# A change to a kernel

A Trainium2 kernel in Tile. Each change is traced through the code before it is run; then its result is given, and at the end why.

## The inputs

From the reference program:

~~~python
D_MODEL = 1024
BATCH = 1
SEQ = 1024
DEPTH = 1
PLE_DIM = 256
D_RG = D_MODEL // 2
RG_BLOCKS = 8
RG_BLOCK = D_RG // RG_BLOCKS
CONV_WIDTH = 4
RG_C = 8.0
D_HG = D_MODEL // 2
HG_HEAD_DIM = 128
HG_HEADS = D_HG // HG_HEAD_DIM
HG_CHUNK = 64
D_MIX = D_RG + D_HG
D_IN = 2 * D_RG + 4 * D_HG
EPS = 1e-6
DEPTH_2 = 2
CHUNK = 64
Q_BLOCK = 128
N_A = DEPTH_2 // 2
N_B = DEPTH_2 - N_A
ALPHA = (2.0 * DEPTH_2) ** 0.25
BETA = (8.0 * DEPTH_2) ** -0.25
A_HEAD_DIM = 64
A_HEADS = D_MODEL // A_HEAD_DIM
LORA_W = 64
LORA_A = 64
LORA_G = 128
GN_EPS = 64e-5
B_HEAD_DIM = 64
B_HEADS = D_MODEL // (2 * B_HEAD_DIM)
SUBLN_EPS = 1e-5
REL_BUCKETS = 32
REL_MAX_DIST = 128
D_FF = 4 * D_MODEL
LN_EPS = 1e-5
_drawn_inputs = setup_inputs
def setup_inputs(seed=0):
    out = dict(first_inputs(seed))
    for name, value in second_inputs(seed + 1).items():
        if name != "x":
            out[name + "_2"] = value
    return out
def setup_inputs(seed=0):
    import zlib
    import numpy as np
    out = dict(_drawn_inputs(seed))
    spreads = {}
    factors = {'rg_ba': 8.0,
     'rg_bx': 7.06,
     'hg_lb': 8.0,
     'ple_norm_w': 3.186,
     'b_ple_gate': 3.121,
     'a_w1_2': 8.0,
     'a_w2_2': 8.0,
     'a_a0_2': 7.095,
     'a_k_k_2': 6.255,
     'a_k_a_2': 5.414,
     'a_lnx_g_2': 5.913,
     'a_lnx_b_2': 8.0,
     'b_subln_g_2': 5.21}
    for name, (base, spread) in spreads.items():
        noise = np.random.default_rng([zlib.crc32(name.encode()), seed]).standard_normal(out[name].shape)
        drawn = base * np.exp(spread * noise) if base else spread * noise
        out[name] = __import__('jax').numpy.asarray(drawn.astype(out[name].dtype))
    for name, factor in factors.items():
        out[name] = (out[name] * factor).astype(out[name].dtype)
    return out
~~~

## The kernel

This version passes the check below. Parts that the changes do not touch are left out, as marked.

~~~python
import math
from contextlib import ExitStack
import concourse.bass as bass
from concourse import mybir
F32 = mybir.dt.float32
F32R = mybir.dt.float32r
I32 = mybir.dt.int32
AF = mybir.ActivationFunctionType
ALU = mybir.AluOpType
AX = mybir.AxisListType
PSUM = bass.MemoryType.PSUM
DRAM = bass.MemoryType.DRAM
P = 128
T = 1024
D = 1024
# ... lines 16 to 26 left out
def cols(j):
    return slice(j * P, j * P + P)
def half(h):
    return slice(h * H2, h * H2 + H2)
class Net:
# ... lines 32 to 35 left out
    def pool(self, ctx, name, bufs, side="left", space=None):
        kw = {} if space is None else {"space": space}
        if space is not DRAM:
            kw["reuse_waits"] = "tile"
        if space is None:
            kw["side"] = side
        return ctx.enter_context(self.tc.tile_pool(name=name, bufs=bufs, **kw))
# ... lines 43 to 66 left out
    def unit(self, wp, src, r0, nk, colstarts, width):
# ... lines 68 to 73 left out
        for i, c in enumerate(colstarts):
            for k0 in range(0, nk, kk):
# ... lines 76 to 78 left out
                s = slice(i * width, (i + 1) * width)
# ... lines 80 to 83 left out
        n = len(ks)
        for i, k in enumerate(ks):
            ah, al = wl(k)
            bh, bl = xr(k)
            nc.tensor.matmul(out=ps, lhsT=ah, rhs=bh, start=first and i == 0, stop=False)
            nc.tensor.matmul(out=ps, lhsT=ah, rhs=bl, start=False, stop=False)
            nc.tensor.matmul(out=ps, lhsT=al, rhs=bh, start=False, stop=last and i == n - 1)
    def transp(self, out, in_):
        p = in_.shape[0]
        b = in_.base_partition() if callable(in_.base_partition) else in_.base_partition
        self.nc.tensor.transpose(out, in_, self.ident[b : b + p, b : b + p])
    def tok_to_feat(self, pp, src, put):
        for g in range(2):
            ps = pp.tile([P, 512], F32, tag="ax", name="psT", bufs=self.axb)
            for i in range(4):
                self.transp(ps[:, cols(i)], src[:, cols(4 * g + i)])
            put(g, ps.rearrange("p (a b) -> p a b", a=4))
    def setup(self):
        nc, t, cp = self.nc, self.t, self.cp
        c = cp.tile([P, t["c_cst"].shape[1]], F32, name="cst")
        nc.scalar.dma_start(out=c, in_=t["c_cst"])
        self.ident = c[:, 0:128]
        self.glam = c[:, 128:256]
        self.wkvm = c[:, 256:384]
        self.bones = c[:, 384:512]
        self.sel2 = c[:, 512:514]
        self.epsc = c[:, 514:515]
        self.scan = c[:, 516:1028]
        rows1 = [("conv_w", 16), ("conv_b", 4), ("rg_ba", 4), ("rg_bx", 4), ("rg_lambda", 4), ("hg_lb", 8), ("hg_norm_w", 1)]
        rows2 = [("a_mu_2", 48), ("a_w0_2", 8), ("a_a0_2", 8), ("a_k_k_2", 8), ("a_k_a_2", 8), ("a_r_k_2", 8)]
        self.vec = {}
        with ExitStack() as ctx:
            sp = self.pool(ctx, "vs", 1)
            pp = self.pool(ctx, "vp", 2, space=PSUM)
            for i, rows in enumerate((rows1, rows2)):
                r = sp.tile([P, P], F32, name=f"vr{i}")
                nr = sum(n for _, n in rows)
                o = 0
                for name, n in rows:
                    a = t[name]
                    fl = a.rearrange(" ".join("abcd"[: len(a.shape)]) + " -> (" + " ".join("abcd"[: len(a.shape)]) + ")")
                    nc.gpsimd.dma_start(out=r[o : o + n, :], in_=fl.rearrange("(r p) -> r p", p=P))
                    o += n
                ps = pp.tile([P, P], F32, name="vps")
                self.transp(ps[:, :nr], r[:nr, :])
                v = cp.tile([P, nr], F32, name=f"vec{i}")
                nc.scalar.copy(out=v, in_=ps[:, :nr])
                o = 0
                for name, n in rows:
                    self.vec[name] = v[:, o : o + n]
                    o += n
    def stage1(self, yh, yl):
        nc, t = self.nc, self.t
        with ExitStack() as ctx:
            up = self.pool(ctx, "u", 1)
            uh = up.tile([P, NK, T], F32R, name="uh")
            ul = up.tile([P, NK, T], F32R, name="ul")
            wp = self.pool(ctx, "w1", 2)
            self.wraw = 2
            pp = self.pool(ctx, "ps1", 4, space=PSUM)
            with ExitStack() as c2:
                xp = self.pool(c2, "x1", 2)
                nw = self.rowvec(xp, t["norm_mix_w"][0], "nmw")
                for h in range(2):
                    ssq = xp.tile([P, 4], F32, name="ssq")
                    xs = []
                    for i in range(4):
                        m = 4 * h + i
                        x = xp.tile([P, D], F32, tag="x", name="x", bufs=4)
                        nc.sync.dma_start(out=x, in_=t["x"][0, m * P : m * P + P, :])
                        jk = xp.tile([P, D], F32, tag="junk", name="junk", bufs=1)
                        self.act(jk, x, AF.Square, accum_out=ssq[:, i : i + 1])
                        xs.append(x)
                    ms = xp.tile([P, 4], F32, name="ms")
                    self.ts(ms, ssq, 1.0 / D, ALU.mult, EPS, ALU.add)
                    rs = self.rsqrt(xp, ms, 4)
                    for i in range(4):
                        m = 4 * h + i
                        self.stt(xs[i], xs[i], rs[:, i : i + 1], nw, ALU.mult, ALU.mult)
                        def put(g, ps, m=m):
# ... lines 164 to 170 stand in the diff
                ("h", 0), ("h", 1), ("r", 0), ("h", 2), ("h", 3), ("r", 1),
            ]
            def colsof(u):
                if u[0] == "h":
                    return [1536 + u[1] * P, 1024 + u[1] * P, 2048 + u[1] * P, 2560 + u[1] * P]
                j = 2 * u[1]
                return [j * P, 512 + j * P, (j + 1) * P, 512 + (j + 1) * P]
            subs = []
            for u in units:
                for q, c in enumerate(colsof(u)):
                    subs.append((u, q, c))
            loaded = {}
            def load(i):
                if i < len(subs):
                    loaded[i] = self.unit(wp, t["w_in"][0], 0, NK, [subs[i][2]], P)
            load(0)
            load(1)
            load(2)
            st = {}
            for i, (u, part, c) in enumerate(subs):
                wh, wl = loaded.pop(i)
                pss = []
                for h in range(2):
                    ps = pp.tile([P, 512], F32, tag="mm", name="psmm")
                    self.mm3(
                        ps,
                        lambda k: (wh[:, k], wl[:, k]),
                        lambda k: (uh[:, k, half(h)], ul[:, k, half(h)]),
                        range(NK),
                    )
                    pss.append(ps)
                load(i + 3)
                if u[0] == "r":
                    j = 2 * u[1] + part // 2
                    if part % 2 == 0:
                        st = self.rg_x(wk, pp, j, pss)
                    else:
                        self.rg_g(wk, j, pss, st, yh, yl)
                elif part == 0:
                    st = self.gla_f(wk, pss)
                elif part == 1:
                    self.gla_q(wk, u[1], pss, st)
                elif part == 2:
                    self.gla_v(wk, pp, pss, st)
                else:
                    self.gla(wk, sm, pp, u[1], pss, st, yh, yl)
    def rg_setup(self, sm, gp):
        nc, t = self.nc, self.t
        lam = self.vec["rg_lambda"]
        cp = self.cp
        z = sm.tile([P, 4], F32, name="rga")
        e = sm.tile([P, 4], F32, name="rgb")
        p = sm.tile([P, 4], F32, name="rgc")
        self.ts(z, lam, -1.0, ALU.mult)
        self.tt(z, lam, z, ALU.max)
        self.act(e, z, AF.Exp, scale=-1.0)
        self.ts(z, e, 2.0, ALU.add)
        nc.vector.reciprocal(out=z, in_=z)
        self.tt(z, z, e, ALU.mult)
        self.tt(e, z, z, ALU.mult)
        terms = [2.0 / (2 * i + 1) for i in range(10)]
        nc.vector.memset(p, terms[-1])
        for c in terms[-2::-1]:
            self.tt(p, p, e, ALU.mult)
            self.ts(p, p, c, ALU.add)
        self.tt(p, p, z, ALU.mult)
        self.ts(z, lam, -1.0, ALU.mult, 0.0, ALU.max)
        self.tt(p, p, z, ALU.add)
        self.sp8 = cp.tile([P, 4], F32, name="sp8")
        self.nsp8 = cp.tile([P, 4], F32, name="nsp8")
        self.ts(self.sp8, p, 8.0, ALU.mult)
        self.ts(self.nsp8, p, -8.0, ALU.mult)
        hl = self.vec["hg_lb"]
        m = sm.tile([P, 4], F32, name="rgm")
        e0 = sm.tile([P, 8], F32, name="rge")
        self.tt(m, hl[:, 0:4], hl[:, 4:8], ALU.max)
        self.tt(e0[:, 0:4], hl[:, 0:4], m, ALU.subtract)
        self.tt(e0[:, 4:8], hl[:, 4:8], m, ALU.subtract)
        self.act(e0, e0, AF.Exp)
        self.lb = cp.tile([P, 4], F32, name="lb")
        self.oml = cp.tile([P, 4], F32, name="oml")
        self.tt(m, e0[:, 0:4], e0[:, 4:8], ALU.add)
        nc.vector.reciprocal(out=m, in_=m)
        self.tt(self.lb, e0[:, 0:4], m, ALU.mult)
        self.ts(self.oml, self.lb, -1.0, ALU.mult, 1.0, ALU.add)
        self.gw = {}
        for name in ("rg_wa", "rg_wx"):
            w = gp.tile([P, 4, P], F32, name=name)
            nc.gpsimd.memset(w, 0.0)
            for b in range(2):
                r = slice(64 * b, 64 * b + 64)
                nc.gpsimd.dma_start(
                    out=w[r, :, r], in_=t[name][0].rearrange("(j b) i o -> b i j o", b=2)[b]
                )
            self.gw[name] = w
    def rg_x(self, wk, pp, j, pss):
        nc = self.nc
        cw, cb = self.vec["conv_w"], self.vec["conv_b"]
        prev_x = None
        st = []
        for h in range(2):
            cx = wk.tile([P, 516], F32, tag="cx", name="cx", bufs=2)
            if h == 0:
                nc.vector.memset(cx[:, 0:4], 0.0)
            else:
# ... lines 276 to 282 stand in the diff
            pr = pp.tile([P, 512], F32, tag="ax", name="pr")
# ... lines 284 to 292 stand in the diff
        return st
    def rg_g(self, wk, j, pss, st, yh, yl):
# ... lines 295 to 311 stand in the diff
            as_.append(a)
        prev_h = None
        for h in range(2):
            (r, g), th, sg = st[h], ths[h], sgs[h]
            self.act(th, th, AF.Sqrt)
            if h == 0:
                nc.vector.memset(th[:, 0:1], 1.0)
            self.tt(g, g, th, ALU.mult)
            nc.vector.tensor_tensor_scan(
                out=r, data0=as_[h], data1=g, initial=0.0 if h == 0 else prev_h[:, 511:512], op0=ALU.mult, op1=ALU.add
            )
            prev_h = r
            self.tt(sg, r, sg, ALU.mult)
            self.split(yh[:, j, half(h)], yl[:, j, half(h)], sg)
    def gla_f(self, wk, pss):
# ... lines 327 to 333 stand in the diff
    def gla_q(self, wk, hd, pss, st):
        nc = self.nc
# ... lines 336 to 342 stand in the diff
        for s in st["s"]:
# ... lines 344 to 350 stand in the diff
            self.tt(qe, qe, s, ALU.mult)
            self.stt(ke, ke, self.oml[:, hd : hd + 1], b, ALU.mult, ALU.mult)
# ... lines 353 to 364 stand in the diff
        nc = self.nc
# ... lines 366 to 378 stand in the diff
            )
# ... lines 380 to 403 stand in the diff
                else:
                    self.stt(Sn, S, eb[:, 64 * c + 63 : 64 * c + 64], d, ALU.mult, ALU.add)
                S = Sn
            po = pp.tile([P, 512], F32, tag="ax", name="po")
            for m in range(4):
                o = po[:, cols(m)]
                nc.tensor.matmul(out=o, lhsT=sc[:, cols(m)], rhs=vk[:, cols(m)], start=True, stop=False, skip_group_check=True)
                for b in range(2):
                    s0 = states[2 * m + b]
                    if s0 is None:
# ... lines 414 to 420 stand in the diff
            self.ts(ss, ss, 1.0 / P, ALU.mult, EPS, ALU.add)
            rs = self.rsqrt(sm, ss, 4)
            self.tt(
                sq.rearrange("p (m n) -> p m n", m=4), po.rearrange("p (m n) -> p m n", m=4),
                rs.unsqueeze(2).to_broadcast([P, 4, P]), ALU.mult,
            )
            py = pp.tile([P, 512], F32, tag="ax", name="py")
            for m in range(4):
                self.transp(py[:, cols(m)], sq[:, cols(m)])
            self.stt(gs, py, self.vec["hg_norm_w"], gs, ALU.mult, ALU.mult)
            self.split(yh[:, 4 + hd, half(h)], yl[:, 4 + hd, half(h)], gs)
    def stage2(self, yh, yl, xf, x1d):
        nc, t = self.nc, self.t
        with ExitStack() as ctx:
            wp = self.pool(ctx, "w2", 2)
            self.wraw = 2
            rp = self.pool(ctx, "r2", 1)
            wk = self.pool(ctx, "wk2", 2)
            pp = self.pool(ctx, "ps2", 4, space=PSUM)
            X = []
            for m in range(NT):
                x = rp.tile([P, D], F32, name=f"x{m}")
                nc.sync.dma_start(out=x, in_=t["x"][0, m * P : m * P + P, :])
                X.append(x)
            nw = rp.tile([P, D], F32, tag="nw", name="nw")
            nc.sync.dma_start(out=nw, in_=t["ple_norm_w"][0].partition_broadcast(P))
            pt = rp.tile([P, 2, T], F32, name="pt")
            for m in range(NT):
                pm = wk.tile([P, 256], F32, tag="pm", name="pm", bufs=1)
                nc.sync.dma_start(out=pm, in_=t["p"][0, 0, m * P : m * P + P, :])
                ps = pp.tile([P, 512], F32, tag="ax", name="psp")
                for i in range(2):
                    self.transp(ps[:, cols(i)], pm[:, cols(i)])
                nc.scalar.copy(out=pt[:, :, cols(m)], in_=ps[:, :256].rearrange("p (a b) -> p a b", a=2))
            def act(k):
                return yh[:, k, cols(m)], yl[:, k, cols(m)]
            for q in range(4):
                c = slice(256 * q, 256 * q + 256)
                wh, wl = self.unit(wp, t["w_out"][0], 0, NK, [256 * q], 256)
                for m in range(NT):
                    ps = pp.tile([P, 512], F32, tag="mm", name="psm")[:, :256]
                    self.mm3(ps, act, lambda k: (wh[:, k], wl[:, k]), range(NK))
                    self.tt(X[m][:, c], X[m][:, c], ps, ALU.add)
                    if q < 3:
                        continue
                    hn = self.rms(wk, X[m], nw)
                    def put(g, ps, m=m):
                        self.split(yh[:, 4 * g : 4 * g + 4, cols(m)], yl[:, 4 * g : 4 * g + 4, cols(m)], ps)
                    self.tok_to_feat(pp, hn, put)
            fw = rp.tile([P, D], F32, tag="nw", name="fw")
            nc.sync.dma_start(out=fw, in_=t["final_norm_w"].partition_broadcast(P))
            for q in range(4):
                c = slice(256 * q, 256 * q + 256)
                wh, wl = self.unit(wp, t["w_ple_gate"][0], 0, NK, [256 * q], 256)
                wpl = wk.tile([P, 2, 256], F32, tag="wpl", name="wpl")
                nc.sync.dma_start(out=wpl, in_=t["w_ple_proj"][0][:, c].rearrange("(k p) f -> p k f", p=P))
                bg = wk.tile([P, 256], F32, tag="bg", name="bg")
                nc.sync.dma_start(out=bg, in_=t["b_ple_gate"][0][c].partition_broadcast(P))
                for m in range(NT):
                    ps = pp.tile([P, 512], F32, tag="mm", name="psg")[:, :256]
                    self.mm3(ps, act, lambda k: (wh[:, k], wl[:, k]), range(NK))
                    pq = pp.tile([P, 512], F32, tag="ax", name="pq")[:, :256]
                    for k in range(2):
                        nc.tensor.matmul(out=pq, lhsT=pt[:, k, cols(m)], rhs=wpl[:, k], start=k == 0, stop=k == 1)
                    g = wk.tile([P, 256], F32, tag="g", name="g")
                    self.tt(g, ps, bg, ALU.add)
                    self.act(g, g, AF.Sigmoid)
                    self.tt(g, pq, g, ALU.mult)
                    self.tt(X[m][:, c], X[m][:, c], g, ALU.add)
                    if q < 3:
                        continue
                    x1 = self.rms(wk, X[m], fw)
                    nc.sync.dma_start(out=x1d[m * P : m * P + P, :], in_=x1)
                    self.to_xf(pp, x1, xf, m)
    def to_xf(self, pp, x1, xf, m):
        def put(g, ps):
            self.nc.scalar.copy(out=xf[:, 4 * g : 4 * g + 4, 1 + m * P : 1 + m * P + P], in_=ps)
        self.tok_to_feat(pp, x1, put)
    def rms(self, wk, x, w):
        r = wk.tile([P, D], F32, tag="rms", name="rmsx", bufs=1)
# ... lines 501 to 518 left out
    def stage3a(self, cx, xf, abd, vd, wkv):
        nc, t = self.nc, self.t
        with ExitStack() as ctx:
# ... lines 522 to 557 left out
                x = wk.tile([P, H2], F32, tag="wk", name="mx")
# ... lines 559 to 564 left out
            def lora_w(nm, lo, n):
                raw = wp.tile([P, NK, P], F32, tag="wr", name="lraw", bufs=2)
                src = t[nm][0].rearrange("(k p) f -> p k f", p=P)
# ... lines 568 to 577 left out
            def steps_mix(i, h, dst):
                return [lambda k=k: dst.append(mix1(i, k, h * H2, "m")) for k in range(NK)]
            def steps_v(h, xv):
                t0 = h * H2
                st = {}
                def step(nh, q):
                    if q == 0:
                        st["ps"] = [pp.tile([P, 512], F32, tag="ax", name="psv") for _ in range(4)]
                    ps = st["ps"]
                    wh, wl = self.unit(wp, t["a_w_v_2"][0], 2 * q * P, 2, [512 * nh], 512)
                    for m in range(4):
                        self.mm3(
                            ps[m],
                            lambda k: (xv[2 * q + k][0][:, cols(m)], xv[2 * q + k][1][:, cols(m)]),
# ... lines 592 to 594 left out
                            v = wk.tile([P, 512], F32, tag="wk", name="v")
# ... lines 596 to 602 left out
            def dense(nm, f, x):
                wh, wl = self.unit(wp, t[nm][0], 0, NK, [f * P], P)
# ... lines 605 to 607 left out
            def steps_k(xk, ks, n16):
                st = {}
                def step(f):
# ... lines 611 to 616 left out
                    sq = wk.tile([P, 512], F32, tag="wk", name="sq")
                    self.act(sq, p, AF.Square, scale=self.vec["a_k_k_2"][:, f : f + 1])
                    nc.tensor.matmul(out=pn, lhsT=h16[:, f], rhs=sq, start=f == 0, stop=f == NK - 1)
                    ks.append(kr)
                    if f == NK - 1:
                        s = wk.tile([P, 512], F32, tag="wk", name="s16")[:16]
                        self.ts(s, pn, 1e-24, ALU.max)
                        y = wk.tile([P, 512], F32, tag="wk", name="y16")[:16]
                        a = wk.tile([P, 512], F32, tag="wk", name="a16")[:16]
                        self.newton(y, a, s)
                        n16.append(y)
                return [lambda f=f: step(f) for f in range(NK)]
            def steps_wa(h, out):
                st = {}
                def step(i, k):
# ... lines 632 to 637 left out
                    if i == 1 and k == NK - 1:
                        x = wk.tile([P, H2], F32, tag="wk", name="sx")
                        self.act(x[0:64], ps[0:64], AF.Tanh)
                        nc.scalar.copy(out=x[64:128], in_=ps[64:128])
                        th = lp.tile([P, H2], F32R, tag="th", name="th")
                        tl = lp.tile([P, H2], F32R, tag="tl", name="tl")
                        self.split(th, tl, x)
                        out.extend((th, tl))
# ... lines 646 to 654 left out
                        g = wk.tile([P, H2], F32, tag="wk", name="g")
# ... lines 656 to 658 left out
            def steps_r(h, xr, ks, n16, la):
                tail = []
                def step(f):
# ... lines 662 to 666 left out
                    if f < NK:
                        tail.append(self.time_mix(wk, f, h, pr, ks[f], ps, cst, abd))
# ... lines 669 to 686 left out
            solve = w.solve(0, lambda name: pp.tile([P, 512], F32, tag="ax", name=name))
            sides = [[] for _ in range(NK + 2)]
            for i, z in enumerate(solve["scores"]):
                sides[i // 2].append(z)
            sides[2].append(solve["start"])
            for u, z in enumerate(solve["subs"]):
                sides[4 + u // 7].append(z)
            sides[9].append(solve["finish"])
# ... lines 695 to 705 left out
    def time_mix_pe(self, pp, f, n16, la, cst):
        nc = self.nc
        th, tl = la
        w2h, w2l = cst["w2"]
        ps = []
        for b in range(2):
            r = slice(64 * b, 64 * b + 64)
            p = pp.tile([P, 512], F32, tag="sm", name="psl2", bufs=1)
            nc.tensor.matmul(out=p, lhsT=w2h[r, cols(f)], rhs=th[r], start=True, stop=False)
            nc.tensor.matmul(out=p, lhsT=w2h[r, cols(f)], rhs=tl[r], start=False, stop=False)
            nc.tensor.matmul(out=p, lhsT=w2l[r, cols(f)], rhs=th[r], start=False, stop=True)
            ps.append(p)
# ... lines 718 to 720 left out
    def time_mix(self, wk, f, h, pr, kr, ps, cst, abd):
# ... lines 722 to 724 left out
        def tmp(name):
            return wk.tile([P, 512], F32, tag="wk", name=name)
        def v3(x):
            return x.rearrange("p (c n) -> p c n", n=64)
        fc = slice(f, f + 1)
        sg = tmp("sg")
        self.sigmoid(sg, pw, hv[:, 0, fc])
        ta = tmp("ta")
        self.act(ta, pa, AF.Tanh, scale=0.5, bias=hv[:, 1, fc])
        kk = tmp("kk")
        self.stt(kk, kr, self.vec["a_k_k_2"][:, fc], pn, ALU.mult, ALU.mult)
        cs = tmp("cs")
        art = wk.tile([P, 8, 2, 64], F32, tag="ab", name="art", bufs=2)
        bkt = wk.tile([P, 8, 2, 64], F32, tag="ab", name="bkt", bufs=2)
        nc.vector.tensor_tensor_scan(out=cs, data0=self.scan, data1=sg, initial=0.0, op0=ALU.mult, op1=ALU.add)
# ... lines 740 to 742 left out
        ip = sg
        self.act(ip, cs, AF.Exp, scale=WDEC)
        nc.scalar.copy(out=self.pc[:, f, 8 * h : 8 * h + 8], in_=pt[:, :, 64])
        aa, rr, bb, kt = art[:, :, 0], art[:, :, 1], bkt[:, :, 0], bkt[:, :, 1]
# ... lines 747 to 751 left out
        self.tt(kt, v3(ta), v3(ip), ALU.mult)
        self.tt(rr, v3(pr), pt[:, :, 1:65], ALU.mult)
        pd = ip
        self.tt(v3(pd), rr, kt, ALU.mult)
        for n, x in enumerate((art, bkt)):
            nc.sync.dma_start(out=abd[n, f * P : f * P + P, 8 * h : 8 * h + 8], in_=x)
        return f, h, pd, cst
    def time_mix_bonus(self, pp, f, h, pd, cst):
        nc = self.nc
        pb = pp.tile([P, 512], F32, tag="sm", name="pb", bufs=1)
        for m in range(4):
            nc.tensor.matmul(out=pb[:, 2 * m : 2 * m + 2], lhsT=pd[:, cols(m)], rhs=cst["rk"][:, f], start=True, stop=True)
# ... lines 764 to 793 left out
            S = qp.tile([P, 8, 64], F32, tag="S", name="S")
# ... lines 795 to 842 left out
    def wkv_load(self, gp, c, abd):
        nc = self.nc
        ars = tuple(gp.tile([P, 8, P], F32, tag=f"ar{b}", name="ar", bufs=3) for b in range(2))
        lo, hi = slice(0, 64), slice(64, 128)
# ... lines 847 to 852 left out
        for a in range(2):
            o = slice(64 - 64 * a, 128 - 64 * a)
# ... lines 855 to 857 left out
    def wkv_values(self, qp, c, vd):
        keys = (slice(0, 64), slice(64, 128))
        sv, uv = [], []
        for b in range(2):
# ... lines 862 to 866 left out
            sv.append(x[:, 0])
            uv.append(x[:, 1])
        return sv, uv
    def wkv_prepare(self, bank, gp, c, load, out):
        nc = self.nc
        ars, bk = load
        keys = (slice(0, 64), slice(64, 128))
        m = self.wkvm.unsqueeze(1).to_broadcast([P, 4, P])
        out["ars"], out["grs"] = ars, [None, None]
        def gram(b, q):
# ... lines 877 to 882 left out
            for jj in range(4):
                j = 4 * q + jj
                nc.tensor.matmul(out=ps[:, cols(jj)], lhsT=bk[:, j], rhs=ars[b][:, j], start=True, stop=True)
            p3 = ps.rearrange("p (j n) -> p j n", j=4)
            js = slice(4 * q, 4 * q + 4)
            self.tt(ars[b][vr, js, ac], p3[vr, :, ac], m[vr, :, 0:64], ALU.mult)
            self.tt(gr[:, js], p3[:, :, rc], m[:, :, 64:128], ALU.mult)
        def turn(g):
# ... lines 891 to 895 left out
            for i in range(4):
                self.transp(pt[:, cols(i)], bk[:, 4 * g + i])
# ... lines 898 to 905 left out
    def wkv_chunk(self, qp, pp, c, i, prep, xt, S, y, vs, zs, fill):
        nc = self.nc
        ars, grs, bts = prep["ars"], prep["grs"], prep["bts"]
        keys = (slice(0, 64), slice(64, 128))
# ... lines 910 to 919 left out
        for b in range(2):
# ... lines 921 to 928 left out
            zy.append(pz)
# ... lines 930 to 938 left out
        pd = pp.tile([P, 512], F32, tag="ud", name="pds", bufs=1)
        for b in range(2):
            for j in range(8):
                nc.tensor.matmul(
                    out=pd[keys[b], 64 * j : 64 * j + 64], lhsT=bts[b][:, j], rhs=uv[b][:, j], start=True, stop=True
                )
        Sn = qp.tile([P, 8, 64], F32, tag="S", name="S")
        self.tt(Sn, j3(pd), S, ALU.add)
# ... lines 947 to 958 left out
    def wkv_out(self, ep, qp, bank, m, y, lg, lb, g2h, g2l, vd, yod):
# ... lines 960 to 965 left out
        def stats():
# ... lines 967 to 980 left out
            sq = ep.tile([P, D], F32, tag="e2", name="esq", bufs=1)
            self.act(sq, y, AF.Square)
            va = qp.tile([P, 16], F32, tag="va", name="va")
            nc.vector.tensor_reduce(out=va, in_=h3(sq), axis=AX.X, op=ALU.add)
            self.ts(va, va, 1.0 / 64, ALU.mult, GN_EPS, ALU.add)
            st["rs"] = self.rsqrt(qp, va, 16)
        def apply():
# ... lines 988 to 991 left out
            for g in range(2):
                ps = bank("pgate")
                self.mm3(
                    ps, lambda k: (self.sgh[:, cols(m)], self.sgl[:, cols(m)]),
# ... lines 996 to 1010 left out
    def to_feat(self, pp, x, fx, m):
        xh, xl = fx
        def put(q, ps):
            self.split(xh[:, 4 * q : 4 * q + 4, cols(m)], xl[:, 4 * q : 4 * q + 4, cols(m)], ps)
# ... lines 1015 to 1019 left out
    def tail(self, X, fx, wp, srcd, w, resd, ln1, w1, w2, ln2, outd, feats):
# ... lines 1021 to 1025 left out
        with ExitStack() as ctx:
# ... lines 1027 to 1030 left out
            def rows(ap, nm):
                r = wk.tile([P, D], F32, tag="ln" + nm, name="ln" + nm, bufs=1)
# ... lines 1033 to 1042 left out
            def outer(m, q, us, nk, act, first):
                cs = slice(256 * q, 256 * q + 256)
# ... lines 1045 to 1050 left out
            def feat(k, m):
                return xh[:, k, cols(m)], xl[:, k, cols(m)]
# ... lines 1053 to 1086 left out
            def down(c, m, q, u):
                outer(m, q, [u], 4, lambda k: (hid[c, k][0][:, cols(m)], hid[c, k][1][:, cols(m)]), c == 0)
# ... lines 1089 to 1154 left out
    def attn_block(self, qp, K, kqd, qb):
        nc = self.nc
        lo, hi = slice(0, 64), slice(64, 128)
        v = [d.rearrange("(s p) t -> p s t", p=64)[:, :, cols(qb)] for d in kqd]
        kt, c0 = K[min(qb // 2, 2)]
        o = slice(qb * P - c0, qb * P - c0 + P)
        qa = qp.tile([P, 16, P], F32R, tag="qa", name="qa")
        qc = qp.tile([P, 16, P], F32R, tag="qc", name="qc")
        for s in (slice(0, 8), slice(8, 16)):
            for dst, src in (
                (kt[lo, s, o], v[0]), (kt[hi, s, o], v[1]), (qa[lo, s], v[2]),
# ... lines 1166 to 1169 left out
    def attention(self, c2, fx, wp, stripd, kqd, od):
        nc, t = self.nc, self.t
        xh, xl = fx
        with ExitStack() as ctx:
# ... lines 1174 to 1178 left out
            for src, d, sc in ((t["b_w_kv_2"], 0, 1.0), (t["b_w_q_2"][0], 2, 0.125)):
                for u in range(8):
                    wh, wl = self.unit(wp, src, 0, NK, [P * u], P)
                    for h in range(2):
# ... lines 1183 to 1188 left out
                        self.act(oh, ps, AF.Copy, scale=sc)
                        ol = wk.tile([P, 512], F32R, tag="ol", name="okql")
                        self.stt(ol, ps, sc, oh.bitcast(F32), ALU.mult, ALU.subtract)
# ... lines 1192 to 1194 left out
            K = [(kp.tile([P, 16, 256], F32R, name="k0"), 0)]
            qps = [self.pool(ctx, "qst0", 1, side="right")]
            first = self.attn_block(qps[0], K, kqd, 0)
            for q in range(4):
                us = [self.unit(wp, t["b_w_kv_2"], H2 * n, 4, [D + 256 * q], 256) for n in range(2)]
                for m in range(NT):
                    ps = pp.tile([P, 512], F32, tag="mm", name="psv")[:, :256]
                    self.mm3(
                        ps, lambda k: (xh[:, k, cols(m)], xl[:, k, cols(m)]),
# ... lines 1204 to 1208 left out
            K.append((kq.tile([P, 16, 256], F32R, name="k1"), 256))
            K.append((kq.tile([P, 16, 512], F32R, name="k2"), 512))
            qps.append(self.pool(ctx, "qst1", 1))
            self.attn_blocks(ctx, V, K, qps, kqd, first, od)
    def attn_blocks(self, ctx, V, K, qps, kqd, first, od):
        nc = self.nc
        wk = self.pool(ctx, "wkq", 2)
        pp = self.pool(ctx, "psq", 2, space=PSUM)
        qs, Os, ss = {0: first}, {}, {}
        def scores(ps, qb, j, s):
# ... lines 1219 to 1222 left out
            for kt, c0 in K:
                n = min(nk - c0, kt.shape[2])
# ... lines 1225 to 1229 left out
                nc.tensor.matmul(out=o, lhsT=qa[:, sub], rhs=kt[:, sub, :n], start=True, stop=False, skip_group_check=True)
                nc.tensor.matmul(out=o, lhsT=qc[:, sub], rhs=kt[:, sub, :n], start=False, stop=far, skip_group_check=True)
# ... lines 1232 to 1234 left out
                r = slice(b0 - nk + 256, c0 + n - nk + 256)
                nc.tensor.matmul(out=o, lhsT=self.identr, rhs=self.bh[:, j, r], start=False, stop=False, skip_group_check=True)
                nc.tensor.matmul(out=o, lhsT=self.identr, rhs=self.bl[:, j, r], start=False, stop=True, skip_group_check=True)
        def weights(qb, j):
# ... lines 1239 to 1248 left out
            else:
                pss = []
                for s in range(2):
# ... lines 1252 to 1254 left out
                    pss.append(ps)
            for s in range(2):
                e = wk.tile([P, T], F32, tag="e", name="e", bufs=6)[:, :nk]
                self.act(e, pss[s], AF.Exp, bias=mx[:, s : s + 1], accum_out=sm[:, s : s + 1])
                es.append(e)
            return es, sm
        def combine(qb, j, es, sm):
# ... lines 1262 to 1266 left out
            for g in range(0, qb + 1, 4):
                n = min(4, qb + 1 - g)
                pT = pp.tile([P, 512], F32, tag="t", name="pT")
                for i in range(n):
                    self.transp(pT[:, cols(i)], es[0][:, cols(g + i)])
                nc.scalar.copy(out=pt[:, g : g + n], in_=pT[:, : n * P].rearrange("p (a b) -> p a b", b=P))
            return pt, r
        def values(qb, j, pt, r):
# ... lines 1275 to 1278 left out
            for kb in range(qb + 1):
                nc.tensor.matmul(out=po, lhsT=pt[:, kb], rhs=V[kb][:, cols(j)], start=kb == 0, stop=kb == qb)
            o = Os[qb][:, cols(j)]
            self.act(o, po, AF.Copy, scale=r[:, 0:1])
            sq = wk.tile([P, P], F32, tag="osq", name="osq")
            self.act(sq, o, AF.Square, accum_out=ss[qb][:, j : j + 1])
        def norm(qb):
# ... lines 1286 to 1288 left out
            for j in range(8):
                self.stt(O[:, cols(j)], O[:, cols(j)], rs[:, j : j + 1], self.subg, ALU.mult, ALU.mult)
# ... lines 1291 to 1356 left out
class Wkv:
    GQ = 4
    def __init__(self, net, sp, abd, sad, sxd, snd):
        self.net, self.nc, self.sp, self.abd = net, net.nc, sp, abd
        self.sad, self.sxd, self.snd = sad, sxd, snd
        self.keys = (slice(0, 64), slice(64, 128))
        self.lo = (slice(0, 32), slice(64, 96))
        self.hi = (slice(32, 64), slice(96, 128))
        self.off, self.x = {}, {}
    def solve(self, q, bank):
# ... lines 1367 to 1372 left out
        def scores(i):
# ... lines 1374 to 1388 left out
            for b in range(2):
                for r, t in ((lo[b], slice(0, 32)), (hi[b], slice(32, 64))):
# ... lines 1391 to 1467 left out
    same = (i[:, None] // 64) == (i[None, :] // 64)
# ... lines 1469 to 1509 left out
~~~

## The check

Each version is built for the chip and then run in the instruction-level simulator with its race detector on. The run must end, and the outputs must be finite and agree with the reference within bounds. A version can fail by a data race, a semaphore race, a deadlock, NaN or inf, wrong values, a read of memory that it has not written, or a refusal by the build. The simulator fills memory that was never written with NaN and refuses most reads of bytes that still belong to an earlier tile. Tile gives a tile its slot at its first write; tiles of one tag take their slots in the order in which the code first writes them, while other ready work may be reordered; a deadlock over slots is found when the kernel is built.

## Change 1, to the kernel above

~~~diff
--- before.py
+++ after.py
@@ -164,7 +164,7 @@
                             self.split(uh[:, 4 * g : 4 * g + 4, cols(m)], ul[:, 4 * g : 4 * g + 4, cols(m)], ps)
                         self.tok_to_feat(pp, xs[i], put)
             ctx2 = ctx
-            wk = self.pool(ctx2, "wk1", 18)
+            wk = self.pool(ctx2, "wk1", 3)
             sm = self.pool(ctx2, "sm1", 2)
             self.rg_setup(sm, self.pool(ctx2, "gw", 1))
             units = [
@@ -276,7 +276,7 @@
                 nc.scalar.copy(out=cx[:, 1:4], in_=prev_x[:, 513:516])
             nc.scalar.copy(out=cx[:, 4:516], in_=pss[h])
             prev_x = cx
-            y = wk.tile([P, 512], F32, tag="wk", name="cv")
+            y = wk.tile([P, 512], F32, tag="tmp", name="cv", bufs=3)
             self.ts(y, cx[:, 4:516], cw[:, 12 + j : 13 + j], ALU.mult, cb[:, j : j + 1], ALU.add)
             for tap in range(3):
                 self.stt(y, cx[:, 1 + tap : 513 + tap], cw[:, 4 * tap + j : 4 * tap + j + 1], y, ALU.mult, ALU.add)
@@ -284,9 +284,9 @@
             nc.tensor.matmul(out=pr, lhsT=self.gw["rg_wa"][:, j], rhs=y, start=True, stop=True)
             pi = pp.tile([P, 512], F32, tag="ax", name="pi")
             nc.tensor.matmul(out=pi, lhsT=self.gw["rg_wx"][:, j], rhs=y, start=True, stop=True)
-            r = wk.tile([P, 512], F32, tag="wk", name="r")
+            r = wk.tile([P, 512], F32, tag="s", name="r", bufs=4)
             self.act(r, pr, AF.Sigmoid, bias=self.vec["rg_ba"][:, j : j + 1])
-            g = wk.tile([P, 512], F32, tag="wk", name="gi")
+            g = wk.tile([P, 512], F32, tag="ke", name="gi", bufs=4)
             self.act(g, pi, AF.Sigmoid, bias=self.vec["rg_bx"][:, j : j + 1])
             self.tt(g, g, y, ALU.mult)
             st.append((r, g))
@@ -295,17 +295,17 @@
         nc = self.nc
         sgs, ths, as_ = [], [], []
         for h in range(2):
-            sg = wk.tile([P, 512], F32, tag="wk", name="sg")
+            sg = wk.tile([P, 512], F32, tag="gs", name="sg", bufs=2)
             self.act(sg, pss[h], AF.Sigmoid)
             self.tt(sg, pss[h], sg, ALU.mult)
             sgs.append(sg)
         for h in range(2):
-            th = wk.tile([P, 512], F32, tag="wk", name="th")
+            th = wk.tile([P, 512], F32, tag="qe", name="th", bufs=3)
             self.act(th, st[h][0], AF.Tanh, scale=self.sp8[:, j : j + 1])
             ths.append(th)
         for h in range(2):
             r, th = st[h][0], ths[h]
-            a = wk.tile([P, 512], F32, tag="wk", name="a")
+            a = wk.tile([P, 512], F32, tag="vk", name="a", bufs=2)
             self.act(a, r, AF.Exp, scale=self.nsp8[:, j : j + 1])
             self.act(r, a, AF.Square)
             self.stt(th, r, 1.0, th, ALU.add, ALU.mult)
@@ -327,7 +327,7 @@
         st = {"s": [], "ke": []}
         for h in range(2):
             for nm, sc in (("s", 1.0), ("ke", -1.0)):
-                x = wk.tile([P, 512], F32, tag="wk", name=nm)
+                x = wk.tile([P, 512], F32, tag=nm, name=nm, bufs=4)
                 self.act(x, pss[h], AF.Sigmoid, scale=sc)
                 st[nm].append(x)
         return st
@@ -336,7 +336,7 @@
         st["qe"] = []
         for h in range(2):
             q, s = pss[h], st["s"][h]
-            qe = wk.tile([P, 512], F32, tag="wk", name="qe")
+            qe = wk.tile([P, 512], F32, tag="qe", name="qe", bufs=3)
             self.act(qe, q, AF.Sigmoid)
             self.stt(qe, q, P ** -0.5, qe, ALU.mult, ALU.mult)
             st["qe"].append(qe)
@@ -344,7 +344,7 @@
             self.act(s, s, AF.Ln, scale=self.oml[:, hd : hd + 1], bias=self.lb[:, hd : hd + 1])
         for h in range(2):
             s, ke, qe = st["s"][h], st["ke"][h], st["qe"][h]
-            b = wk.tile([P, 512], F32, tag="wk", name="b")
+            b = wk.tile([P, 512], F32, tag="tmp", name="b", bufs=3)
             nc.vector.tensor_tensor_scan(out=b, data0=self.scan, data1=s, initial=0.0, op0=ALU.mult, op1=ALU.add)
             self.act(s, b, AF.Exp)
             self.act(b, b, AF.Exp, scale=-1.0)
@@ -353,12 +353,12 @@
     def gla_v(self, wk, pp, pss, st):
         st["vk"] = []
         for h in range(2):
-            vt = wk.tile([P, 512], F32, tag="wk", name="vt")
+            vt = wk.tile([P, 512], F32, tag="tmp", name="vt", bufs=3)
             self.nc.scalar.copy(out=vt, in_=pss[h])
             pv = pp.tile([P, 512], F32, tag="ax", name="pv")
             for m in range(4):
                 self.transp(pv[:, cols(m)], vt[:, cols(m)])
-            vk = wk.tile([P, 512], F32, tag="wk", name="vk")
+            vk = wk.tile([P, 512], F32, tag="vk", name="vk", bufs=2)
             self.nc.scalar.copy(out=vk, in_=pv)
             st["vk"].append(vk)
     def gla(self, wk, sm, pp, hd, pss, st, yh, yl):
@@ -366,13 +366,13 @@
         S = None
         gss = []
         for h in range(2):
-            gs = wk.tile([P, 512], F32, tag="wk", name="gs")
+            gs = wk.tile([P, 512], F32, tag="gs", name="gs", bufs=2)
             self.act(gs, pss[h], AF.Sigmoid)
             self.tt(gs, pss[h], gs, ALU.mult)
             gss.append(gs)
         for h in range(2):
             gs, vk, qe, ke, eb = gss[h], st["vk"][h], st["qe"][h], st["ke"][h], st["s"][h]
-            kd = wk.tile([P, 512], F32, tag="wk", name="kd")
+            kd = wk.tile([P, 512], F32, tag="tmp", name="kd", bufs=3)
             self.tt(
                 kd.rearrange("p (c n) -> p c n", n=64), ke.rearrange("p (c n) -> p c n", n=64),
                 eb.rearrange("p (c n) -> p c n", n=64)[:, :, 63:64].to_broadcast([P, 8, 64]), ALU.mult,
@@ -380,24 +380,24 @@
             pk = pp.tile([P, 512], F32, tag="ax", name="pk")
             for m in range(4):
                 self.transp(pk[:, cols(m)], kd[:, cols(m)])
-            kt = wk.tile([P, 512], F32, tag="wk", name="kt")
+            kt = wk.tile([P, 512], F32, tag="tmp", name="kt", bufs=3)
             nc.scalar.copy(out=kt, in_=pk)
             psc = pp.tile([P, 512], F32, tag="ax", name="psc")
             for m in range(4):
                 nc.tensor.matmul(out=psc[:, cols(m)], lhsT=ke[:, cols(m)], rhs=qe[:, cols(m)], start=True, stop=True)
-            sc = wk.tile([P, 512], F32, tag="wk", name="sc")
+            sc = wk.tile([P, 512], F32, tag="tmp", name="sc", bufs=3)
             self.tt(
                 sc.rearrange("p (m n) -> p m n", m=4), psc.rearrange("p (m n) -> p m n", m=4),
                 self.glam.unsqueeze(1).to_broadcast([P, 4, P]), ALU.mult,
             )
+            pds = [pp.tile([P, 512], F32, tag="ax", name="pd") for b in range(2)]
+            for c in range(8):
+                m, r = c // 2, slice(64 * (c % 2), 64 * (c % 2) + 64)
+                nc.tensor.matmul(out=pds[c % 2][:, cols(m)], lhsT=kt[r, cols(m)], rhs=vk[r, cols(m)], start=True, stop=True)
             states = []
             for c in range(8):
                 states.append(S)
-                m, r = c // 2, slice(64 * (c % 2), 64 * (c % 2) + 64)
-                if c % 4 == 0:
-                    pd = pp.tile([P, 512], F32, tag="ax", name="pd")
-                d = pd[:, cols(c % 4)]
-                nc.tensor.matmul(out=d, lhsT=kt[r, cols(m)], rhs=vk[r, cols(m)], start=True, stop=True)
+                d = pds[c % 2][:, cols(c // 2)]
                 Sn = sm.tile([P, P], F32, tag="S", name="S", bufs=10)
                 if S is None:
                     nc.vector.tensor_copy(Sn, d)
@@ -414,7 +414,7 @@
                         continue
                     q = qe[:, m * P + 64 * b : m * P + 64 * b + 64]
                     nc.tensor.matmul(out=o[64 * b : 64 * b + 64], lhsT=q, rhs=s0, start=False, stop=b == 1, skip_group_check=True)
-            sq = wk.tile([P, 512], F32, tag="wk", name="sq")
+            sq = wk.tile([P, 512], F32, tag="tmp", name="sq", bufs=3)
             self.act(sq, po, AF.Square)
             ss = sm.tile([P, 4], F32, name="gss")
             nc.vector.tensor_reduce(out=ss, in_=sq.rearrange("p (m n) -> p m n", m=4), axis=AX.X, op=ALU.add)
~~~

### Trace

1. Hunks in order.
- `wk1` default `bufs` 18 to 3.
- `rg_x`: `cv` to tag tmp (3), `r` to s (4), `gi` to ke (4).
- `rg_g`: `sg` to gs (2), `th` to qe (3), `a` to vk (2).
- `gla_f`: `s` and `ke` to tags s and ke (4 each).
- `gla_q`: `qe` to qe (3), `b` to tmp.
- `gla_v`: `vt` to tmp, `vk` to vk (2).
- `gla`: `gs` to gs (2); `kd`, `kt`, `sc` to tmp. The eight state matmuls move into their own loop and write two PSUM tiles `pds` of tag ax, indexed `pds[c % 2][:, cols(m)]`.
- `sq` to tmp.

2. SBUF space. Each tile is [128, 512] fp32, 2 KiB per partition. New slots: tmp 3 + s 4 + ke 4 + gs 2 + qe 3 + vk 2 = 18, so 36 KiB, equal to the old 18 slots of tag wk. `cx` keeps its own `bufs=2`. Every printed `wk.tile` call in stage 1 now passes `bufs`, and each tag gets the same count at every call. The total is unchanged.

3. Tag s, 4 slots. Do more than four tiles live at once? A head unit writes two `s` tiles in `gla_f`. They are last read in `gla` as `eb`: `self.stt(Sn, S, eb[:, 64 * c + 63 : 64 * c + 64], d, ...)`. An r unit writes two `r` tiles in `rg_x`, last read at `self.tt(sg, r, sg, ALU.mult)`, with `prev_h[:, 511:512]` read from r0 while r1 is written. Order of units: h0, h1, r0 (j=0,1), h2, h3, r1 (j=2,3). Each part holds two tiles. Tiles 5 and 6 wait only on readers of tiles 1 and 2, which come earlier in the code and need nothing later. Tag ke has the same pattern with `ke` and `gi`.

4. Tags gs and vk, 2 slots each. Is exactly two enough?
- `gss` holds two tiles. Both end at `self.split(yh[:, 4 + hd, half(h)], ..., gs)`.
- `sgs` holds two, ending at `self.split(yh[:, j, half(h)], ..., sg)`.
- `vk` 0 and 1 are last read as `rhs=vk[:, cols(m)]` in the `po` matmuls.
- `a` 0 and 1 are last read as `data0=as_[h]`.

The next pair of each tag is written in a later part, after all those readers in code order. No reader of an old pair needs a tile of the new pair. The peak is 2 in both tags. Tag qe also peaks at 2 (`qe` pair, or `ths` pair) against 3 slots.

5. Tag tmp, 3 slots, run for head 0.
- `gla_q`: b0, b1, each dead after `self.stt(ke, ke, self.oml..., b, ...)`.
- `gla_v`: vt0, vt1, each dead after its four transposes.
- `gla`, h=0: kd0, kt0, sc0, sq0. kd0 is read only by the transposes into `pk`. kt0 is read only by the eight `pds` matmuls. sc0 is read by the `po` matmuls.

sq0 is the fourth tile in a row and needs one of kd0, kt0, sc0 freed. `self.act(sq, po, AF.Square)` follows `po`, and kd0 died before kt0 could be written. For h=1, kd1 needs kt0 or sc0 free, and both are dead once `po` of h=0 is issued. The last trip, head 3 at h=1, repeats this. In `rg_x`, `cv` is last read at `self.tt(g, g, y, ALU.mult)` in its own trip, and `prev_x` is `cx`, not `y`. Three slots carry the sequence.

6. Can reordering let a later tile take a slot that an earlier one needs? Within a tag, first writes follow code order, so this cannot happen inside one tag. Across tags, steps 3 to 5 show every slot wait pointing to a reader earlier in the code. All waits then point backwards in one order and cannot form a ring.

7. PSUM tag ax. Pool `ps1` has `bufs` 4, tags mm and ax, 8 banks in all. `tok_to_feat` passes `bufs=self.axb`, whose value is in lines left out. The printed ax calls in stage 1 take the pool's 4. Sequence in `gla` at h=0: pk, psc, pds0, pds1, po, py.
- pk dies at `nc.scalar.copy(out=kt, in_=pk)`.
- psc dies at the `sc` product.
- pds0 and pds1 are first written at c=0 and c=1, and both live until the state chain reaches c=6 and c=7.
- po is first written after pk and psc are dead.

The forced peak is two (pds0 with pds1). Later it is po then py, since `self.tt(sq..., po..., rs...)` precedes the transposes into py. The tile count per trip is the same six as before.

8. Indices of the new loop. c=0: m=0, r=0:64, out `pds[0][:, 0:128]`. c=1: m=0, r=64:128, `pds[1][:, 0:128]`. c=4: m=2, r=0:64, `pds[0][:, 256:384]`. c=7: m=3, r=64:128, `pds[1][:, 384:512]`. The reader takes `pds[c % 2][:, cols(c // 2)]`: c=0 gives pds0 0:128, c=5 gives pds1 256:384, c=7 gives pds1 384:512. With m = c // 2 these are the written blocks. `lhsT=kt[r, cols(m)]` and `rhs=vk[r, cols(m)]` are unchanged, with K=64, 128 output partitions and 128 fp32 columns. All 512 columns of both tiles are written before any read.

9. Do the repeated `start=True` writes into one bank harm each other? The Trainium skill, "PSUM — Partial Sum Buffer", states that `first_mm` clears the written-bits of the bank and leaves the data. Each matmul here has `start=True, stop=True`, and nothing accumulates, so the four blocks of each bank stay readable.

10. Row tiles. The same page warns that two TensorE writes from different row tiles of one tiling mode into one bank and quadrant collide. Now pds0 receives only r=0:64 matmuls and pds1 only r=64:128. Both are live together, so they sit in different banks. The eight matmuls run back to back without a mixed-row bank. The following `po` matmuls contract over 128 rows into a tile of their own. Slot reuse of a `pds` bank waits for the VectorE readers of that tile.

11. Removed code. `m` and `r` are no longer set in the `states` loop. The printed remainder uses `d`, `S`, `eb` and `c`, and `for m in range(4)` rebinds `m` for `po`. The removed matmuls held waits on `kt` and `vk`, which move with them. The reads `nc.vector.tensor_copy(Sn, d)` and the `stt` are generated by Tile against the bank's writers, all earlier in the code. Each has one PSUM tensor input, `d`, on VectorE, which is legal.

12. Stale data. Each retagged tile is fully written by its first instruction over [128, 512]: `ts`, `act`, `scalar.copy`, the scan, or `tt` through a full rearrange. No name is read after its tag partner replaces it: `st` is rebound at part 0 of each unit and again at part 2 of an r unit, and the retagged tiles that `st` does not hold are locals of one call.

13. Weighing. No slot ring, index mismatch or bank conflict follows from the printed lines. The riskiest accesses are sq0 as the fourth tmp tile, closed by kd0 dying at `self.transp(pk[:, cols(m)], kd[:, cols(m)])`, and the back-to-back row-tile matmuls, closed by `out=pds[c % 2]`. The remaining risk is a slot deadlock at build time from the tight two-slot tags. The version is expected to pass.

Verdict before the run: it passes the check (chance of passing: 88 in 100).

### Result

The version passed the check.

## Why change 1 passed

A near version failed with a data race:

~~~text
PsumBankConflict: PSUM bank conflict (core 0): PE WRITE(pd_686) and the earlier PE WRITE(pd_686) both use PSUM bank 0, partitions 0-31, and nothing orders them: the earlier instruction is PE instruction #280 and engine PE is only synchronized with PE instructions through #270. PSUM collision: two Tensor Engine matmuls from different row tiles (stationary operands at SBUF partitions 0 and 64, tiling mode 64x128) write the same PSUM bank quadrant (partitions 0-127 and 0-127) without ordering. The PE array runs different row tiles of one tiling mode concurrently; on trn2 this is NRT error 1004 (PSUM_COLLISION) at 4 or more fp32 columns per matmul and silently wrong sums at 1-2 columns.
[cut]
~~~

From that version to this one:

~~~diff
--- before.py
+++ after.py
@@ -391,14 +391,12 @@
                 self.glam.unsqueeze(1).to_broadcast([P, 4, P]), ALU.mult,
             )
-            pds = []
+            pds = [pp.tile([P, 512], F32, tag="ax", name="pd") for b in range(2)]
             for c in range(8):
                 m, r = c // 2, slice(64 * (c % 2), 64 * (c % 2) + 64)
-                if c % 4 == 0:
-                    pds.append(pp.tile([P, 512], F32, tag="ax", name="pd"))
-                nc.tensor.matmul(out=pds[-1][:, cols(c % 4)], lhsT=kt[r, cols(m)], rhs=vk[r, cols(m)], start=True, stop=True)
+                nc.tensor.matmul(out=pds[c % 2][:, cols(m)], lhsT=kt[r, cols(m)], rhs=vk[r, cols(m)], start=True, stop=True)
             states = []
             for c in range(8):
                 states.append(S)
-                d = pds[c // 4][:, cols(c % 4)]
+                d = pds[c % 2][:, cols(c // 2)]
                 Sn = sm.tile([P, P], F32, tag="S", name="S", bufs=10)
                 if S is None:
~~~

The easiest place to break was the state loop in `gla`. The change moves its eight matmuls together, and `r` alternates between `kt[0:64]` and `kt[64:128]`, two row tiles. The deciding rule is in the Trainium skill, "PSUM — Partial Sum Buffer", and the message agrees with it: two TensorE writes from different row tiles of one tiling mode into one bank and quadrant collide unless ordered.

`out=pds[c % 2][:, cols(m)]` keeps it right. pds0 takes c = 0, 2, 4, 6 (rows 0:64), pds1 takes c = 1, 3, 5, 7 (rows 64:128). Both tiles are live together, so they hold different banks.

The near version wrote `pds[-1][:, cols(c % 4)]`, so c = 0 to 3 shared one tile with rows alternating 0, 64, 0, 64. Its message names two PE writes of `pd_686` in bank 0, stationary operands at partitions 0 and 64; the pair is likely c = 0 and c = 1.

The original kernel also mixed row tiles in one `pd`. There the VectorE read of `d` stood in code between consecutive matmuls on that bank, and the cross-engine waits through it likely ordered them. Hoisting the loop removed that. The chip is not run.

The trace in hindsight. The forecast was right. Step 10 decided it: each `pds` tile receives one row tile only, which is the line the near version lacked. No conclusion of a step is found false, but step 3 miscounts: an r unit calls `rg_x` twice, at parts 0 and 2, so it writes four `r` tiles, two per call; its argument on the four slots stands. Step 7 named the left-out value of `self.axb` and did not guess it. Step 5 took the last reader of `b` from the last line of `gla_q`, and the diff shows `def gla_v` on the next line, so no later reader is hidden. Step 11 listed the waits on `kt` and `vk` but not the ordering through the interleaved read of `d` that the hoist removed; step 10 makes that ordering unnecessary. The result settles the doubt of step 13: the two-slot tags gs and vk and the three-slot tag tmp build without a slot deadlock.

To carry over. When matmuls of one tiling mode whose operands start at different SBUF partitions (0 and 64) and whose outputs share a quadrant are moved back to back, check that each row tile writes its own live PSUM tile or that the writes are ordered. Disjoint columns of one bank do not separate them.
